# A change to a kernel

A Trainium2 kernel in Tile for eight cores. Each change is traced through the code before it is run; then its result is given, and at the end why.

## The inputs

From the reference program:

~~~python
D_MODEL = 1024
BATCH = 1
SEQ = 512
DEPTH = 1
CHUNK = 64
N_MEM = 256
HEAD_DIM = 64
FOX_HEADS = 8
CHUNK_HEADS = 8
FOX_WIDTH = FOX_HEADS * HEAD_DIM
CHUNK_WIDTH = CHUNK_HEADS * HEAD_DIM
IN_COLS = 3 * FOX_WIDTH + FOX_HEADS + 3 * CHUNK_WIDTH
Q_BLOCK = 128
LEFT_CHUNKS = 8
REL_CLIP = 128
NUM_REL = CHUNK + REL_CLIP
MEM_HEADS = 4
MEM_HEAD_DIM = D_MODEL // MEM_HEADS
D_FF = -(-8 * D_MODEL // 768) * 256
EPS = 1e-6
NEG_INF = -1e30
kernel_name = "hybrid_fox_chunkrel_memxattn_block"
_drawn_inputs = setup_float32
def setup_float32(seed: int = 0) -> dict:
    key = jax.random.key(0)
    ks = jax.random.split(key, 24)
    def nrm(k, shape, scale):
        return scale * jax.random.normal(k, shape, jnp.float32)
    def gain(k, n):
        return 1.0 + nrm(k, (DEPTH, n), 0.05)
    s_d = D_MODEL ** -0.5
    w_in = jnp.concatenate([
        nrm(ks[0], (DEPTH, D_MODEL, 3 * FOX_WIDTH), s_d),
        nrm(ks[1], (DEPTH, D_MODEL, FOX_HEADS), 0.1 * s_d),
        nrm(ks[2], (DEPTH, D_MODEL, 3 * CHUNK_WIDTH), s_d),
    ], axis=-1)
    b_fgate = jnp.linspace(3.0, 7.0, FOX_HEADS)[None, :] + nrm(ks[3], (DEPTH, FOX_HEADS), 0.3)
    return {
        "x": jax.random.normal(ks[4], (BATCH, SEQ, D_MODEL), jnp.float32),
        "mem": jax.random.normal(ks[5], (BATCH, N_MEM, D_MODEL), jnp.float32),
        "g_mix_pre": gain(ks[6], D_MODEL),
        "w_in": w_in,
        "b_fgate": b_fgate,
        "rel_bias": nrm(ks[7], (DEPTH, CHUNK_HEADS, NUM_REL), 0.5),
        "g_fox_out": gain(ks[8], FOX_WIDTH),
        "g_chunk_out": gain(ks[9], CHUNK_WIDTH),
        "w_out": nrm(ks[10], (DEPTH, D_MODEL, D_MODEL), s_d),
        "g_mix_post": gain(ks[11], D_MODEL),
        "g_mem_pre": gain(ks[12], D_MODEL),
        "g_mem_kv": gain(ks[13], D_MODEL),
        "w_mem_q": nrm(ks[14], (DEPTH, D_MODEL, D_MODEL), s_d),
        "w_mem_kv": nrm(ks[15], (DEPTH, D_MODEL, 2 * D_MODEL), s_d),
        "w_mem_o": nrm(ks[16], (DEPTH, D_MODEL, D_MODEL), s_d),
        "g_mem_post": gain(ks[17], D_MODEL),
        "g_ffn_pre": gain(ks[18], D_MODEL),
        "w_gate_up": nrm(ks[19], (DEPTH, D_MODEL, 2 * D_FF), s_d),
        "w_down": nrm(ks[20], (DEPTH, D_FF, D_MODEL), D_FF ** -0.5),
        "g_ffn_post": gain(ks[21], D_MODEL),
    }
def setup_float32(seed=0):
    import zlib
    import numpy as np
    out = dict(_drawn_inputs(seed))
    spreads = {}
    factors = {}
    for name, (base, spread) in spreads.items():
        noise = np.random.default_rng([zlib.crc32(name.encode()), seed]).standard_normal(out[name].shape)
        drawn = base * np.exp(spread * noise) if base else spread * noise
        out[name] = __import__('jax').numpy.asarray(drawn.astype(out[name].dtype))
    for name, factor in factors.items():
        out[name] = (out[name] * factor).astype(out[name].dtype)
    return out
def setup_inputs():
    return {k: jnp.asarray(v).astype(jnp.bfloat16) for k, v in setup_float32(0).items()}
~~~

## The kernel

This version passes the check below. Parts that the changes do not touch are left out, as marked.

~~~python
import concourse.bass as bass
from concourse import mybir
BF = mybir.dt.bfloat16
F32 = mybir.dt.float32
ACT = mybir.ActivationFunctionType
OP = mybir.AluOpType
AX = mybir.AxisListType
NEG = -1e30
EPS = 1e-6
GROUPS = [list(range(8))]
SYNC = mybir.DependencyInfo(mybir.DependencyClass.Sync, mybir.DependencyReason.DATA)
def input_shard_spec():
    return {
        "mem": (None, "hbm", None),
        "w_mem_q": (None, None, ("core_a", "core_b")),
        "w_mem_o": (None, ("core_a", "core_b"), None),
    }
def kernel(tc, ins, outs):
    nc = tc.nc
    out = outs[0]
    V, S, T, P, G = nc.vector, nc.scalar, nc.tensor, nc.sync, nc.gpsimd
    def after(dma, inst):
        tc.add_manual_dep(dma.ins, inst.ins.name, SYNC, reason="hold a bulk load back")
    with (
        tc.manual_schedule(),
        tc.tile_pool(name="w", bufs=1) as wp,
        tc.tile_pool(name="rot", bufs=2) as rp,
        tc.tile_pool(name="att", bufs=4) as tp8,
        tc.tile_pool(name="dram", bufs=1, space=bass.MemoryType.DRAM) as dp,
        tc.tile_pool(name="psS", bufs=4, space=bass.MemoryType.PSUM) as pS,
        tc.tile_pool(name="psM", bufs=3, space=bass.MemoryType.PSUM) as pM,
        tc.tile_pool(name="psW", bufs=1, space=bass.MemoryType.PSUM) as pW,
    ):
        pools = {"S": pS, "M": pM, "W": pW}
        def ps(tag="M", shape=(128, 512), dt=F32):
            return pools[tag].tile(list(shape), dt, tag="ps" + tag, name="ps" + tag)
        ecm = tc.tile_pool(name="early", bufs=1)
        ep = ecm.__enter__()
        ident = wp.tile([128, 128], BF, name="ident")
        V.memset(ident[:], 0.0)
        fk = wp.tile([128, 2], F32, name="fk")
        V.memset(fk[:, 0:1], 1.0)
        V.memset(fk[:, 1:2], 0.0)
        ones = wp.tile([128, 512], BF, name="ones")
        V.memset(ones[:], 1.0)
        jrev = wp.tile([128, 128], BF, name="jrev")
        V.memset(jrev[:], 0.0)
        triu = wp.tile([128, 128], BF, name="triu")
# ... lines 49 to 55 stand in the diff
            epsb[n] = wp.tile([128, 1], F32, name=f"eps{n}")
            V.memset(epsb[n][:], n * EPS)
        pair = wp.tile([128, 128], F32, name="pair")
        V.memset(pair[:], 0.0)
        mfl = wp.tile([128, 256], F32, name="mfl")
        V.memset(mfl[:], 0.0)
        nlf = wp.tile([128, 8, 2], BF, name="nlf")
        V.memset(nlf[:], 0.0)
        nlo = wp.tile([128, 8, 2], BF, name="nlo")
        V.memset(nlo[:], 0.0)
        hl = wp.tile([128, 4, 64], BF, name="hl")
        V.memset(hl[:], 0.0)
# ... lines 68 to 76 stand in the diff
        h0 = (gpid % 4) * 2
# ... lines 78 to 128 stand in the diff
        wk = ep.tile([128, 8, 256], BF, name="wk")
# ... lines 130 to 156 stand in the diff
        vpid = nc.vector.partition_id()
        flag = wp.tile([128, 1], F32, name="flag")
# ... lines 159 to 177 stand in the diff
        mT = ep.tile([128, 8, 128], BF, name="mT")
        wqT = ep.tile([128, 2, 1024], BF, name="wqT")
        kvT = ep.tile([128, 4, 128], BF, name="kvT")
        am = wp.tile([128, 8, 128], BF, name="am")
        bm = wp.tile([128, 1024], BF, name="bm")
        def mem_t():
            t = ps("M", (128, 1024), BF)
            for k in range(8):
                T.transpose(t[:, k * 128:k * 128 + 128], mems[:, k * 128:k * 128 + 128], ident[:])
            S.copy(mT[:].rearrange("p a b -> p (a b)"), t[:])
        def mem_wq(d):
            t = ps("M", (128, 1024), BF)
            for k in range(8):
                T.transpose(t[:, k * 128:k * 128 + 128], wq[:, k, d * 128:d * 128 + 128], ident[:])
            if d == 0:
                S.copy(wqT[:, d, :], t[:])
            else:
# ... lines 195 to 339 stand in the diff
            t = ps("M", (128, 1024), BF)
            for h in range(2):
# ... lines 342 to 362 stand in the diff
                kt = b * 4 + k
                for d in range(2):
                    T.matmul(t[:, k * 128:k * 128 + 128], lhsT=wqT[:, d, kt * 128:kt * 128 + 128], rhs=kvT[:, d, :], start=(d == 0), stop=(d == 1))
            V.tensor_tensor(out=am[:, b * 4:b * 4 + 4, :], in0=t[:].rearrange("p (a b) -> p a b", a=4),
                            in1=gm16[:, b * 4:b * 4 + 4].unsqueeze(2).to_broadcast([128, 4, 128]), op=OP.mult)
        def mem_b(n):
            t = ps("M")
# ... lines 370 to 415 stand in the diff
            return ap.rearrange("p (a b) -> p a b", a=8)
        def gb(g):
            return g.unsqueeze(2).to_broadcast([128, 8, 64])
        def rstd(src_sq, name, dt=F32):
            t = ps("M")
            for k in range(8):
                T.matmul(t[:, 0:64], lhsT=ones[:, 0:128], rhs=src_sq[:, k * 64:k * 64 + 64], start=(k == 0), stop=(k == 7))
            l = rp.tile([128, 64], F32, name="rstdl")
            S.activation(out=l[:], in_=t[:, 0:64], func=ACT.Ln, bias=epsb[1024][:])
            r = wp.tile([128, 64], dt, name=name)
            S.activation(out=r[:], in_=l[:], func=ACT.Exp, scale=-0.5)
            return r
        def rbb(r):
            return r[:].unsqueeze(1).to_broadcast([128, 8, 64])
        def proj64(w, rhs):
            t = ps("S")
            for c in range(8):
                for k in range(8):
                    T.matmul(t[:, c * 64:c * 64 + 64], lhsT=w[:, k, c * 128:c * 128 + 128], rhs=rhs(k), start=(k == 0), stop=(k == 7))
            return t
        def post(y, g, res, name, nwarm):
            sq = wp.tile([128, 512], BF, name="post_sq")
            S.activation(out=sq[:], in_=y[:], func=ACT.Square)
            yg = wp.tile([128, 512], BF, name="post_yg")
            V.tensor_tensor(out=r8(yg[:]), in0=r8(y[:]), in1=gb(g), op=OP.mult)
            r = rstd(sq, name + "r", BF)
            if nwarm:
                warm(sq[:, 0:128], nwarm)
            u = wp.tile([128, 512], BF, name="post_u")
            V.tensor_tensor(out=r8(u[:]), in0=r8(yg[:]), in1=rbb(r), op=OP.mult)
# ... lines 446 to 460 stand in the diff
            mem_a(0)
            mem_a(1)
            osq = wp.tile([128, 512], BF, name="post_sq")
            S.activation(out=osq[:], in_=of, func=ACT.Square)
# ... lines 465 to 471 stand in the diff
                T.matmul(t[:, (k // 4) * 64:(k // 4) * 64 + 64], lhsT=ones[:, 0:128], rhs=osq[:, k * 64:k * 64 + 64], start=(k % 4 == 0), stop=(k % 4 == 3))
            ro = wp.tile([128, 128], F32, name="ro")
            isqrt(ro[:], t[:, 0:128], 512)
            mem_kv(1)
            onr = rp.tile([128, 512], BF, name="tmpb")
            for b in range(2):
                V.tensor_tensor(out=onr[:, b * 256:b * 256 + 256].rearrange("p (a b) -> p a b", a=4), in0=og[:, b * 256:b * 256 + 256].rearrange("p (a b) -> p a b", a=4),
                                in1=ro[:, b * 64:b * 64 + 64].unsqueeze(1).to_broadcast([128, 4, 64]), op=OP.mult)
            mix = proj64(wout, lambda k: onr[:, k * 64:k * 64 + 64])
            x1 = post(mix, gpo, xTo, "p1", 0)
            mem_b(0)
            bcopy = mem_b(1)
            incb = cc.remote_dma_broadcast_einops(ball[:], bm[:], remote_sem=cc.sems[1], repeat="R p f -> S p R f")
            cc.wait_inc(cc.sems[0], inca, acquire=[aall[:]])
            cc.wait_inc(cc.sems[1], incb, acquire=[ball[:]])
        gpp = ps("M")
        for q in range(4):
            T.matmul(gpp[32 * q:32 * q + 32, 0:256], lhsT=ones[0:1, 0:32], rhs=gprow[:, 256 * q:256 * q + 256], start=True, stop=True, tile_position=(0, 32 * q))
        gpost = wp.tile([128, 256], BF, name="gpost")
        S.activation(out=gpost[:], in_=gpp[:, 0:256], func=ACT.Copy, scale=32.0)
        ecm.__exit__(None, None, None)
# ... lines 493 to 497 left out
        wdr = ins["w_down"][0]
        hold = P.dma_start(out=wg[:], in_=wgu[:, :, bass.ds(pid * 352, 352)])
        after(hold, bcopy)
        P.dma_start(out=wu[:], in_=wgu[:, :, bass.ds(pid * 352 + 2816, 352)])
        P.dma_start(out=wd[:, 0:2, :], in_=wdr[bass.ds(pid * 352, 256), :].rearrange("(k p) c -> p k c", p=128))
        P.dma_start(out=wd[0:96, 2, :], in_=wdr[bass.ds(pid * 352 + 256, 96), :])
        gcomb = wp.tile([128, 8], F32, name="gcomb")
        G.tensor_tensor(out=gcomb[:], in0=gmpo, in1=gfpre, op=OP.mult)
        x1g = wp.tile([128, 512], BF, name="x1g")
        G.tensor_tensor(out=r8(x1g[:]), in0=r8(x1[:]), in1=gb(gfpre), op=OP.mult)
        x1q = wp.tile([128, 512], BF, name="post_sq")
        V.tensor_tensor(out=x1q[:], in0=x1[:], in1=x1[:], op=OP.mult)
        sc = ps("S")
        r2p = ps("M")
        def sc_mm(k):
            for h in range(2):
                T.matmul(sc[64 * h:64 * h + 64, :], lhsT=x1[:, k * 64:k * 64 + 64],
# ... lines 515 to 517 left out
        for k in range(8):
            for h in range(2):
                T.matmul(r2p[64 * h:64 * h + 64, 0:1], lhsT=x1q[:, k * 64:k * 64 + 64], rhs=ones[:, 0:1], start=(k == 0), stop=(k == 7))
        for k in range(4, 8):
            sc_mm(k)
        warm(x1q[:, 0:128], 7)
        r2 = wp.tile([128, 1], F32, name="r2")
        isqrt(r2[:], r2p[:, 0:1], 1024)
# ... lines 526 to 528 left out
        pe = rp.tile([128, 512], BF, name="tmpa")
        pn = rp.tile([128, 512], BF, name="tmpb")
        rzz = wp.tile([128, 2], F32, name="rzz")
        ptp = ps("M", (128, 1024), BF)
        pT = wp.tile([128, 4, 128], BF, name="pT")
        V.tensor_reduce(out=mx[:], in_=sc[:].rearrange("p (a b) -> p a b", a=2), axis=AX.X, op=OP.max, negate=True)
        V.tensor_scalar(out=nb[:], in0=mx[:], scalar1=r2[:], scalar2=None, op0=OP.mult)
        for a in range(2):
            cs = slice(a * 256, a * 256 + 256)
            S.activation(out=pe[:, cs], in_=sc[:, cs], func=ACT.Exp, scale=r2[:], bias=nb[:, a:a + 1], accum_out=zz[:, a:a + 1])
        for a in range(2):
# ... lines 540 to 542 left out
            for b in range(2 * a, 2 * a + 2):
                T.transpose(ptp[:, b * 128:b * 128 + 128], pn[:, b * 128:b * 128 + 128], ident[:])
            V.tensor_copy(pT[:, 2 * a:2 * a + 2, :].rearrange("p a b -> p (a b)"), ptp[:, cs])
            if a == 0:
                warm(pn[:, 0:128], 2)
        ca = ps("S")
        for a in range(2):
            for c in range(8):
                for b in (2 * a, 2 * a + 1):
                    for h in range(2):
                        T.matmul(ca[:, c * 64:c * 64 + 64], lhsT=ball[:, b + 4 * h, c * 128:c * 128 + 128], rhs=pT[:, b, 64 * h:64 * h + 64],
                                 start=(a == 0 and c == 0 and b == 0 and h == 0), stop=True, skip_group_check=True)
# ... lines 555 to 557 left out
        with tc.collective(replica_groups=GROUPS, shared_outs=[hA[:], hB[:], r3a[:]], sems=3) as cc:
            sq = wp.tile([128, 512], BF, name="post_sq")
            S.activation(out=sq[:], in_=ca[:], func=ACT.Square)
# ... lines 561 to 563 left out
            warm(sq[:, 0:128], 6)
            xg = rp.tile([128, 512], BF, name="tmpa")
            incs = []
            for b, dst in enumerate((hA, hB)):
                hs = slice(256 * b, 256 * b + 256)
                u = rp.tile([128, 256], BF, name="hu")
                V.tensor_tensor(out=u[:].rearrange("p (a b) -> p a b", a=4), in0=ygg[:, hs].rearrange("p (a b) -> p a b", a=4),
                                in1=rr[:].unsqueeze(1).to_broadcast([128, 4, 64]), op=OP.mult)
                V.tensor_tensor(out=xg[:, hs], in0=u[:], in1=x1g[:, hs], op=OP.add)
                incs.append(cc.remote_dma_broadcast_einops(dst[:], xg[:, hs], remote_sem=cc.sems[b], repeat="R p f -> S p R f"))
            yg = wp.tile([128, 512], BF, name="post_u")
            V.tensor_tensor(out=r8(yg[:]), in0=r8(ca[:]), in1=gb(gmpo), op=OP.mult)
            V.tensor_tensor(out=r8(yg[:]), in0=r8(yg[:]), in1=rbb(rr), op=OP.mult)
            x2 = wp.tile([128, 512], BF, name="p2x")
            V.tensor_tensor(out=x2[:], in0=yg[:], in1=x1[:], op=OP.add)
            x2q = wp.tile([128, 512], BF, name="post_sq")
            V.tensor_tensor(out=x2q[:], in0=x2[:], in1=x2[:], op=OP.mult)
            warm(xg[:, 0:128], 7)
            r3 = rstd(x2q, "r3")
            S.preload_act_table_set("silu_and_others")
            incs.append(cc.remote_dma_broadcast_einops(r3a[:], r3[:], remote_sem=cc.sems[2], repeat="R p f -> S p R f"))
# ... lines 585 to 588 left out
        xb = ps("M", (128, 1024), BF)
        for th in range(2):
            for c in range(8):
                q = c // 2
                T.transpose(xb[32 * q:32 * q + 32, th * 256 + (c % 2) * 128:th * 256 + (c % 2) * 128 + 128], x2[:, c * 64 + th * 32:c * 64 + th * 32 + 32], ident[:], tile_position=(0, 32 * q))
        x2r = lp.tile([128, 512], BF, name="x2r")
        S.copy(x2r[:], xb[:, 0:512])
# ... lines 596 to 598 left out
        def gu(t3, which, k0):
            n = 128 if t3 < 2 else 96
            if k0 == 0:
                accs[t3, which] = ps("S" if t3 < 2 else "M")
            a, w = accs[t3, which], (wg, wu)[which]
            for k in range(k0, k0 + 4):
                T.matmul(a[0:n, :], lhsT=w[:, k, t3 * 128:t3 * 128 + n], rhs=ht[k][0][:, :, ht[k][1] * 64:ht[k][1] * 64 + 64], start=(k == 0), stop=(k == 7))
        def gate_out(t3):
            n = 128 if t3 < 2 else 96
            gs = rp.tile([128, 512], F32, name="gs")
            V.tensor_tensor(out=gs[0:n, :], in0=accs[t3, 0][0:n, :], in1=r3f[0:n, :], op=OP.mult)
            sg = rp.tile([128, 512], BF, name="sg")
            S.activation(out=sg[0:n, :], in_=gs[0:n, :], func=ACT.Silu)
            sr = rp.tile([128, 512], F32, name="sr")
            G.tensor_tensor(out=sr[0:n, :], in0=sg[0:n, :], in1=r3f[0:n, :], op=OP.mult)
# ... lines 614 to 633 left out
        S.preload_act_table_set("natural_log_exp_and_others")
# ... lines 635 to 638 left out
        with tc.collective(replica_groups=GROUPS, shared_outs=[p_[:] for p_ in precs] + [f_[:] for f_ in fall], sems=6) as cc:
            incs = []
            def down_mm(t, c, e, th, t3s):
                for t3 in t3s:
                    n = 128 if t3 < 2 else 96
                    T.matmul(t[:, e * 256:e * 256 + 256], lhsT=wd[0:n, t3, c * 128:c * 128 + 128], rhs=actv[0:n, t3, :, th * 32:th * 32 + 32],
                             start=(t3 == 0 and e == 0), stop=True, skip_group_check=True)
            def down(th, pc):
                part = lp.tile([128, 8, 4, 32], BF, name=f"part{th}{pc}")
                ts = [ps("S"), ps("S")]
# ... lines 649 to 653 left out
                for b in range(2):
                    for e in range(2):
                        down_mm(ts[b], pc * 4 + b * 2 + e, e, th, (2,) if th == 0 and pc == 0 else range(3))
                    o = part[:, :, 2 * b:2 * b + 2, :]
# ... lines 658 to 660 left out
                    else:
                        S.copy(o, tv)
                i = th * 2 + pc
                incs.append(cc.remote_dma_broadcast_einops(precs[i][:].rearrange("p r b f -> p r (b f)"), part[:].rearrange("p s b f -> p s (b f)"), remote_sem=cc.sems[i], rearrange="R p S f -> S p R f"))
            def reduce(y, th, pc):
                for r in range(8):
                    for e in range(2):
                        for q in (2 * pc, 2 * pc + 1):
                            T.matmul(y[32 * q:32 * q + 32, e * 128:e * 128 + 128], lhsT=precs[th * 2 + pc][:, r, (q % 2) * 2 + e, :], rhs=ident[:],
                                     start=(r == 0 and e == 0), stop=True, skip_group_check=True, tile_position=(0, 32 * q))
            fins = {}
            def final_a(y, th):
                yj = rp.tile([128, 256], BF, name="yj")
                yss = rp.tile([128, 1], F32, name="yss")
                S.activation(out=yj[:], in_=y[:, 0:256], func=ACT.Square, accum_out=yss[:])
                yg = rp.tile([128, 256], F32, name="yg")
                V.tensor_tensor(out=yg[:], in0=y[:, 0:256], in1=gpost[:], op=OP.mult)
                fins[th] = (yss, yg)
            def final_b(th):
                yss, yg = fins[th]
                yp = ps("M")
                T.matmul(yp[:, 0:1], lhsT=pair[:], rhs=yss[:], start=True, stop=True)
                yr = rp.tile([128, 1], F32, name="yr")
                isqrt(yr[:], yp[:, 0:1], 1024)
                fin = rp.tile([128, 256], BF, name="fin")
                V.scalar_tensor_tensor(out=fin[:], in0=yg[:], scalar=yr[:], in1=x2r[:, th * 256:th * 256 + 256], op0=OP.mult, op1=OP.add)
# ... lines 687 to 696 left out
            y0 = ps("M")
# ... lines 698 to 704 left out
            y1 = ps("M")
# ... lines 706 to 713 left out
~~~

## The check

Each version is built for the chip and then run in the instruction-level simulator with its race detector on. The run must end, and the outputs must be finite and agree with the reference within bounds. A version can fail by a data race, a semaphore race, a deadlock, NaN or inf, wrong values, a read of memory that it has not written, or a refusal by the build. The simulator fills memory that was never written with NaN and refuses most reads of bytes that still belong to an earlier tile. Tile gives a tile its slot at its first write; tiles of one tag take their slots in the order in which the code first writes them, while other ready work may be reordered; a deadlock over slots is found when the kernel is built. The race detector takes semaphore waits and drains, with what follows from them, as order. Queue order serves between TensorE's matmuls and transposes, except in the row-tile case below; on another engine it does not order a compute instruction's write after an earlier compute instruction's read, whatever the distance. It also counts as data races, when nothing orders them, two engines on one PSUM bank and 32-partition quadrant, reads included; two matmuls from different row tiles of one tiling mode into one bank and quadrant; and two Pool instructions in which different Q7 cores both read or both write the same 16 partitions, the cores being counted from each operand's start partition. A wait on an engine's compute instruction covers its earlier compute instructions. Most reads of SBUF or PSUM bytes last written under another tensor's name are refused, padding included.

## Change 1, to the kernel above

~~~diff
--- before.py
+++ after.py
@@ -49,7 +49,7 @@
         V.memset(triu[:], 1.0)
         mk = wp.tile([128, 128], F32, name="mk")
         V.memset(mk[:], 0.0)
-        onesf = wp.tile([128, 128], F32, name="onesf")
+        onesf = wp.tile([128, 1], F32, name="onesf")
         V.memset(onesf[:], 1.0)
         epsb = {}
         for n in (512, 1024):
@@ -68,9 +68,11 @@
         G.affine_select(out=ident[:], in_=ident[:], compare_op=OP.not_equal, fill=1.0, base=0,
                         pattern=[[-1, 128]], channel_multiplier=1)
         x = ins["x"][0]
-        xt = []
         grow = wp.tile([64, 128], BF, name="grow")
         S.dma_start(out=grow[0:8, :], in_=ins["g_mix_pre"][0].rearrange("(k p) -> k p", p=128))
+        bfb = wp.tile([128, 8], BF, name="bfb")
+        S.dma_start(out=bfb[:], in_=ins["b_fgate"][0:1, :].to_broadcast([128, 8]))
+        S.preload_act_table_set("natural_log_exp_and_others")
         rb = ins["rel_bias"][0]
         extd = dp.tile([2, 384], BF, name="extd")
         gpid = nc.gpsimd.partition_id()
@@ -78,51 +80,45 @@
         G.dma_start(out=extd[:, 64:256], in_=rb[bass.ds(h0, 2), :])
         G.dma_start(out=extd[:, 0:64], in_=rb[bass.ds(h0, 2), 0:64])
         G.dma_start(out=extd[:, 256:384].unsqueeze(2), in_=rb[bass.ds(h0, 2), 191:192].unsqueeze(1).to_broadcast([2, 128, 1]))
-        G.affine_select(out=triu[:], in_=triu[:], compare_op=OP.is_ge, fill=0.0, base=0,
-                        pattern=[[1, 128]], channel_multiplier=-1)
+        farb = wp.tile([128, 2, 1], BF, name="farb")
+        G.dma_start(out=farb[:], in_=rb[bass.ds(h0, 2), 191:192].unsqueeze(0).to_broadcast([128, 2, 1]))
         G.affine_select(out=mk[:], in_=mk[:], compare_op=OP.is_ge, fill=NEG, base=0,
                         pattern=[[1, 128]], channel_multiplier=-1)
+        gate0 = G.affine_select(out=triu[:], in_=triu[:], compare_op=OP.is_ge, fill=0.0, base=0,
+                                pattern=[[1, 128]], channel_multiplier=-1)
+        G.affine_select(out=jrev[:], in_=jrev[:], compare_op=OP.not_equal, fill=1.0, base=-127,
+                        pattern=[[1, 128]], channel_multiplier=1)
+        def load_g(n, nm, rows=8):
+            G.dma_start(out=grow[n:n + rows, :], in_=ins[nm][0].rearrange("(k p) -> k p", p=128))
+        load_g(16, "g_mem_pre")
+        load_g(40, "g_fox_out", 4)
+        load_g(44, "g_chunk_out", 4)
+        load_g(8, "g_mix_post")
         hank = wp.tile([128, 2, 256], BF, name="hank")
         ea = extd[:]
         G.dma_start(out=hank[:], in_=bass.AP(tensor=ea.tensor, offset=ea.offset, ap=[[1, 128], [384, 2], [1, 256]]))
-        def load_g(n, nm, rows=8):
-            G.dma_start(out=grow[n:n + rows, :], in_=ins[nm][0].rearrange("(k p) -> k p", p=128))
-        gkrow = wp.tile([8, 128], BF, name="gkrow")
-        G.dma_start(out=gkrow[:], in_=ins["g_mem_kv"][0].rearrange("(k p) -> k p", p=128))
-        gate1 = G.affine_select(out=jrev[:], in_=jrev[:], compare_op=OP.not_equal, fill=1.0, base=-127,
-                                pattern=[[1, 128]], channel_multiplier=1)
-        load_g(24, "g_mem_kv")
-        load_g(16, "g_mem_pre")
-        load_g(48, "g_fox_out", 4)
-        load_g(52, "g_chunk_out", 4)
-        load_g(8, "g_mix_post")
-        load_g(32, "g_mem_post")
-        load_g(40, "g_ffn_pre")
-        gate2 = G.affine_select(out=pair[:], in_=pair[:], compare_op=OP.not_equal, fill=1.0, base=0,
+        gate1 = G.affine_select(out=pair[:], in_=pair[:], compare_op=OP.not_equal, fill=1.0, base=0,
                                 pattern=[[-1, 128]], channel_multiplier=1)
-        S.preload_act_table_set("natural_log_exp_and_others")
-        for i in range(4):
-            t = ep.tile([128, 1024], BF, name=f"x{i}")
-            if i == 2:
-                pid = nc.sync.partition_id()
-            P.dma_start(out=t[:], in_=x[i * 128:(i + 1) * 128, :])
-            xt.append(t)
+        gkvb = ep.tile([128, 1024], BF, name="gkvb")
+        G.dma_start(out=gkvb[:], in_=ins["g_mem_kv"][0:1, :].to_broadcast([128, 1024]))
+        load_g(24, "g_mem_post")
+        load_g(32, "g_ffn_pre")
+        xt = [ep.tile([128, 1024], BF, name=f"x{i}") for i in range(4)]
         win = ins["w_in"][0].rearrange("(k p) c -> p k c", p=128)
-        cb = pid * 128 + (pid // 4) * 1032
         wf = wp.tile([128, 8, 2], BF, name="wf")
         wv = ep.tile([128, 8, 128], BF, name="wv")
         wqm = ep.tile([128, 8, 128], BF, name="wqm")
         wkm = ep.tile([128, 8, 128], BF, name="wkm")
+        mem = ep.tile([128, 1024], BF, name="mem")
+        for i in range(3):
+            P.dma_start(out=xt[i][:], in_=x[i * 128:(i + 1) * 128, :])
+        pid = nc.sync.partition_id()
+        cb = pid * 128 + (pid // 4) * 1032
+        P.dma_start(out=wf[:], in_=win[:, :, bass.ds((pid % 4) * 2 + 1536, 2)])
+        P.dma_start(out=xt[3][:], in_=x[384:512, :])
         P.dma_start(out=wqm[:], in_=win[:, :, bass.ds(cb, 128)])
-        P.dma_start(out=wf[:], in_=win[:, :, bass.ds((pid % 4) * 2 + 1536, 2)])
-        P.dma_start(out=wkm[:], in_=win[:, :, bass.ds(cb + 512, 128)])
-        bfb = wp.tile([128, 2], BF, name="bfb")
-        ph = (pid % 4) * 2
-        P.dma_start(out=bfb[:], in_=ins["b_fgate"][0:1, bass.ds(ph, 2)].to_broadcast([128, 2]))
-        farb = wp.tile([128, 2, 1], BF, name="farb")
-        P.dma_start(out=farb[:], in_=rb[bass.ds(ph, 2), 191:192].unsqueeze(0).to_broadcast([128, 2, 1]))
-        mem = ep.tile([128, 1024], BF, name="mem")
-        P.dma_start(out=mem[:], in_=ins["mem"][0])
+        after(P.dma_start(out=wkm[:], in_=win[:, :, bass.ds(cb + 512, 128)]), gate0)
+        after(P.dma_start(out=mem[:], in_=ins["mem"][0]), gate1)
         P.dma_start(out=wv[:], in_=win[:, :, bass.ds(cb + 1024, 128)])
         hd = pid // 2
         wkv = ins["w_mem_kv"][0].rearrange("(k p) c -> p k c", p=128)
@@ -130,27 +126,25 @@
         wvm = ep.tile([128, 8, 256], BF, name="wvm")
         wq = ep.tile([128, 8, 256], BF, name="wq")
         wo = ep.tile([128, 2, 1024], BF, name="wo")
-        after(P.dma_start(out=wq[:], in_=ins["w_mem_q"][0].rearrange("(k p) c -> p k c", p=128)), gate1)
+        P.dma_start(out=wq[:], in_=ins["w_mem_q"][0].rearrange("(k p) c -> p k c", p=128))
         P.dma_start(out=wk[:], in_=wkv[:, :, bass.ds(hd * 256, 256)])
-        after(P.dma_start(out=wvm[:], in_=wkv[:, :, bass.ds(hd * 256 + 1024, 256)]), gate2)
-        P.dma_start(out=wo[:], in_=ins["w_mem_o"][0].rearrange("(k p) c -> p k c", p=128))
         xown = ep.tile([64, 1024], BF, name="xown")
         P.dma_start(out=xown[:], in_=x[bass.ds(pid * 64, 64), :])
         wout = wp.tile([128, 8, 1024], BF, name="wout")
         wor = ins["w_out"][0].rearrange("(k p) c -> p k c", p=128)
-        for k in range(0, 8, 2):
+        for k in range(0, 4, 2):
             P.dma_start(out=wout[:, k:k + 2, :], in_=wor[:, k:k + 2, :])
         wgu = ins["w_gate_up"][0].rearrange("(k p) c -> p k c", p=128)
         def warm(dep, n):
             w = ps("W")
             for _ in range(n):
-                T.matmul(w[:, :], lhsT=dep, rhs=ones[:], start=True, stop=True)
+                T.matmul(w[0:dep.shape[-1], :], lhsT=dep, rhs=ones[:], start=True, stop=True)
         def isqrt(o, i, n):
             S.activation(out=o, in_=i, func=ACT.Ln, bias=epsb[n][:])
             return S.activation(out=o, in_=o, func=ACT.Exp, scale=-0.5)
         warm(ones[:, 0:128], 3)
         gT = wp.tile([128, 56], F32, name="gT")
-        gmix, gpo, gmp, gkv, gmpo, gfpre, goc = [gT[:, 8 * n:8 * n + 8] for n in range(7)]
+        gmix, gpo, gmp, gmpo, gfpre, goc = [gT[:, 8 * n:8 * n + 8] for n in range(6)]
         gps = ps("M", (128, 1024), BF)
         T.transpose(gps[:, 0:8], grow[0:8, :], ident[0:8, 0:8])
         V.tensor_scalar(out=gmix, in0=gps[:, 0:8], scalar1=32.0, scalar2=None, op0=OP.mult)
@@ -159,19 +153,44 @@
         V.tensor_copy(flag[:], fk[:, bass.ds(vpid // 4, 1)])
         nflag = wp.tile([128, 1], F32, name="nflag")
         V.tensor_scalar(out=nflag[:], in0=flag[:], scalar1=-1.0, scalar2=1.0, op0=OP.mult, op1=OP.add)
+        negf = wp.tile([128, 1], F32, name="negf")
+        V.tensor_scalar(out=negf[:], in0=flag[:], scalar1=-1.0, scalar2=None, op0=OP.mult)
+        bff = wp.tile([128, 2], F32, name="bff")
+        V.tensor_copy(bff[:], bfb[:, bass.ds((vpid % 4) * 2, 2)])
         hT = ep.tile([128, 8, 512], BF, name="hT")
         ss = wp.tile([128, 4], F32, name="ss")
         rx = wp.tile([128, 4], F32, name="rx")
+        def xpose(i, ks):
+            t = ps("S", (128, 1024), BF)
+            for k in ks:
+                T.transpose(t[:, k * 128:k * 128 + 128], xt[i][:, k * 128:k * 128 + 128], ident[:])
+            return t
+        def xout(i, t, ks):
+            k0, n = ks[0], len(ks)
+            V.tensor_copy(hT[:, k0:k0 + n, i * 128:i * 128 + 128], t[:, k0 * 128:k0 * 128 + n * 128].rearrange("p (a b) -> p a b", a=n))
+        fps = ps("M")
+        def gate_mm(i):
+            for k in range(8):
+                T.matmul(fps[:, 2 * i:2 * i + 2], lhsT=hT[:, k, i * 128:i * 128 + 128], rhs=wf[:, k, :], start=(k == 0), stop=(k == 7))
         for i in range(4):
             junk = rp.tile([128, 1024], BF, name="junk")
             S.activation(out=junk[:], in_=xt[i][:], func=ACT.Square, accum_out=ss[:, i:i + 1])
-            t = ps("S", (128, 1024), BF)
-            for k in range(8):
-                T.transpose(t[:, k * 128:k * 128 + 128], xt[i][:, k * 128:k * 128 + 128], ident[:])
+        for i in range(3):
+            t = xpose(i, range(8))
             warm(xt[i][:, 0:128], 1)
-            V.tensor_copy(hT[:, :, i * 128:i * 128 + 128], t[:].rearrange("p (a b) -> p a b", a=8))
+            if i == 2:
+                V.tensor_tensor(out=wf[:], in0=wf[:], in1=gmix.unsqueeze(2).to_broadcast([128, 8, 2]), op=OP.mult)
+                V.tensor_scalar(out=mfl[:, 0:128], in0=mk[:], scalar1=flag[:], scalar2=None, op0=OP.mult)
+            xout(i, t, range(8))
+        for i in range(3):
+            gate_mm(i)
+        warm(wf[:].rearrange("p a b -> p (a b)"), 2)
+        t0 = xpose(3, range(4))
+        t1 = xpose(3, range(4, 8))
+        xout(3, t0, range(4))
+        xout(3, t1, range(4, 8))
         isqrt(rx[:], ss[:], 1024)
-        V.tensor_scalar(out=mfl[:, 0:128], in0=mk[:], scalar1=flag[:], scalar2=None, op0=OP.mult)
+        gate_mm(3)
         mss = wp.tile([128, 1], F32, name="mss")
         mr = wp.tile([128, 1], F32, name="mr")
         mems = ep.tile([128, 1024], BF, name="mems")
@@ -195,145 +214,131 @@
                 V.tensor_copy(wqT[:, d, :], t[:])
         qT = wp.tile([128, 512], BF, name="qT")
         kT = wp.tile([128, 512], BF, name="kT")
-        for k in range(4):
-            V.tensor_scalar(out=wqm[:, k, :], in0=wqm[:, k, :], scalar1=gmix[:, k:k + 1], scalar2=None, op0=OP.mult)
-            S.activation(out=wqm[:, k + 4, :], in_=wqm[:, k + 4, :], func=ACT.Copy, scale=gmix[:, k + 4:k + 5])
-        V.tensor_tensor(out=wf[:], in0=wf[:], in1=gmix.unsqueeze(2).to_broadcast([128, 8, 2]), op=OP.mult)
-        G.tensor_tensor(out=wv[:], in0=wv[:], in1=gmix.unsqueeze(2).to_broadcast([128, 8, 128]), op=OP.mult)
-        fps = ps("M")
+        def scale_v(w, ks):
+            for k in ks:
+                V.tensor_scalar(out=w[:, k, :], in0=w[:, k, :], scalar1=gmix[:, k:k + 1], scalar2=None, op0=OP.mult)
+        def scale_s(w, ks):
+            for k in ks:
+                S.activation(out=w[:, k, :], in_=w[:, k, :], func=ACT.Copy, scale=gmix[:, k:k + 1])
         qp, kp = ps("S"), ps("S")
         def q_mm(k):
             T.matmul(qp[:], lhsT=wqm[:, k, :], rhs=hT[:, k, :], start=(k == 0), stop=(k == 7))
         def k_mm(k):
             T.matmul(kp[:], lhsT=wkm[:, k, :], rhs=hT[:, k, :], start=(k == 0), stop=(k == 7))
-        warm(hT[:, 0, 384:512], 1)
-        for k in range(4):
-            q_mm(k)
-        for i in range(4):
-            for k in range(8):
-                T.matmul(fps[:, 2 * i:2 * i + 2], lhsT=hT[:, k, i * 128:i * 128 + 128], rhs=wf[:, k, :], start=(k == 0), stop=(k == 7))
         rhl = wp.tile([128, 2, 4], BF, name="rhl")
+        fl = wp.tile([128, 4, 2], F32, name="fl")
+        z = wp.tile([128, 4, 2], F32, name="z")
+        az = wp.tile([128, 4, 2], F32, name="az")
+        lz = wp.tile([128, 4, 2], F32, name="lz")
+        nl = wp.tile([128, 4, 2], F32, name="nl")
+        scale_v(wqm, (0, 1))
+        V.tensor_tensor(out=fl[:], in0=fps[:, 0:8].rearrange("p (a b) -> p a b", a=4), in1=rx[:].unsqueeze(2).to_broadcast([128, 4, 2]), op=OP.mult)
+        V.tensor_tensor(out=z[:], in0=fl[:], in1=bff[:].unsqueeze(1).to_broadcast([128, 4, 2]), op=OP.add)
+        V.scalar_tensor_tensor(out=az[:], in0=z[:], scalar=-1.0, in1=z[:], op0=OP.mult, op1=OP.max)
         V.tensor_copy(rhl[:, 0, :], rx[:])
         V.tensor_tensor(out=rhl[:, 1, :], in0=rx[:], in1=rhl[:, 0, :], op=OP.subtract)
-        fl = wp.tile([128, 4, 2], F32, name="fl")
-        V.tensor_tensor(out=fl[:], in0=fps[:, 0:8].rearrange("p (a b) -> p a b", a=4), in1=rx[:].unsqueeze(2).to_broadcast([128, 4, 2]), op=OP.mult)
-        for k in range(4, 8):
+        scale_v(wqm, (2, 3))
+        scale_s(wqm, (4, 5))
+        S.activation(out=lz[:], in_=az[:], func=ACT.Exp, scale=-1.0)
+        S.activation(out=lz[:], in_=lz[:], func=ACT.Ln, bias=onesf[:, 0:1])
+        scale_s(wqm, (6, 7))
+        for k in range(4):
             q_mm(k)
         rbp = ps("M")
         for i in range(4):
             for b in range(2):
                 T.matmul(rbp[:, i * 128:i * 128 + 128], lhsT=rhl[:, b, i:i + 1].to_broadcast([128, 128]), rhs=ident[:], start=(b == 0), stop=(b == 1))
-        for k in range(4):
-            V.tensor_scalar(out=wkm[:, k, :], in0=wkm[:, k, :], scalar1=gmix[:, k:k + 1], scalar2=None, op0=OP.mult)
-        bff = wp.tile([128, 2], F32, name="bff")
-        V.tensor_copy(bff[:], bfb[:])
-        z = wp.tile([128, 4, 2], F32, name="z")
-        V.tensor_tensor(out=z[:], in0=fl[:], in1=bff[:].unsqueeze(1).to_broadcast([128, 4, 2]), op=OP.add)
-        az = wp.tile([128, 4, 2], F32, name="az")
-        V.scalar_tensor_tensor(out=az[:], in0=z[:], scalar=-1.0, in1=z[:], op0=OP.mult, op1=OP.max)
-        for k in range(4, 8):
-            S.activation(out=wkm[:, k, :], in_=wkm[:, k, :], func=ACT.Copy, scale=gmix[:, k:k + 1])
-        lz = wp.tile([128, 4, 2], F32, name="lz")
-        S.activation(out=lz[:], in_=az[:], func=ACT.Exp, scale=-1.0)
-        S.activation(out=lz[:], in_=lz[:], func=ACT.Ln, bias=onesf[:, 0:1])
         rbc = wp.tile([128, 512], F32, name="rbc")
         S.copy(rbc[:], rbp[:])
-        nfar = wp.tile([128, 2], F32, name="nfar")
-        V.tensor_scalar(out=nfar[:], in0=farb[:].rearrange("p a b -> p (a b)"), scalar1=nflag[:], scalar2=-1.0, op0=OP.mult, op1=OP.mult)
-        mfh = wp.tile([128, 2, 256], F32, name="mfh")
-        for h in range(2):
-            V.tensor_scalar(out=mfh[:, h, :], in0=mfl[:], scalar1=nfar[:, h:h + 1], scalar2=None, op0=OP.add)
-        V.memset(mfh[64:128, :, 0:64], NEG)
-        nl = wp.tile([128, 4, 2], F32, name="nl")
+        for k in range(4, 8):
+            q_mm(k)
         V.scalar_tensor_tensor(out=nl[:], in0=z[:], scalar=0.0, in1=lz[:], op0=OP.min, op1=OP.subtract)
-        V.tensor_scalar(out=nl[:], in0=nl[:], scalar1=flag[:], scalar2=-1.0, op0=OP.mult, op1=OP.mult)
-        V.tensor_copy(nlf[:, 4:8, :], nl[:])
-        V.tensor_tensor(out=nlo[:, 4:8, :], in0=nl[:], in1=nlf[:, 4:8, :], op=OP.subtract)
-        V.scalar_tensor_tensor(out=qT[:], in0=qp[:], scalar=0.125, in1=rbc[:], op0=OP.mult, op1=OP.mult)
-        for k in range(4):
-            k_mm(k)
+        V.tensor_scalar(out=nlf[:, 4:8, :], in0=nl[:], scalar1=negf[:], scalar2=None, op0=OP.mult)
+        V.scalar_tensor_tensor(out=nlo[:, 4:8, :], in0=nl[:], scalar=negf[:], in1=nlf[:, 4:8, :], op0=OP.mult, op1=OP.subtract)
         cps = ps("M")
         for j in range(4):
             for src in (nlf, nlo):
                 T.matmul(cps[:, 0:8], lhsT=triu[:] if j == 0 else ones[:, 0:128], rhs=src[:, 4 - j:8 - j, :], start=(j == 0 and src is nlf), stop=(j == 3 and src is nlo))
-        for k in range(4, 6):
-            k_mm(k)
+        scale_v(wkm, range(4))
+        scale_s(wkm, range(4, 8))
         c3 = cps[:, 0:8].rearrange("p (a b) -> p a b", a=4)
         hlv = hl[:].rearrange("p a (h b) -> p a h b", h=2)
         V.tensor_copy(hlv[:, :, :, 0], c3)
         V.tensor_tensor(out=hlv[:, :, :, 1], in0=c3, in1=hlv[:, :, :, 0], op=OP.subtract)
-        mj = rp.tile([128, 1024], BF, name="junk")
-        S.activation(out=mj[:], in_=mem[:], func=ACT.Square, accum_out=mss[:])
-        isqrt(mr[:], mss[:], 1024)
+        nfar = wp.tile([128, 2], F32, name="nfar")
+        G.tensor_scalar(out=nfar[:], in0=farb[:].rearrange("p a b -> p (a b)"), scalar1=nflag[:], scalar2=-1.0, op0=OP.mult, op1=OP.mult)
+        mfh = wp.tile([128, 2, 256], F32, name="mfh")
+        for h in range(2):
+            G.tensor_scalar(out=mfh[:, h, :], in0=mfl[:], scalar1=nfar[:, h:h + 1], scalar2=None, op0=OP.add)
+        G.memset(mfh[64:128, :, 0:64], NEG)
+        for k in range(4):
+            k_mm(k)
         bps = ps("M")
         T.matmul(bps[:], lhsT=jrev[:], rhs=hank[:].rearrange("p a b -> p (a b)"), start=True, stop=True)
         rps = ps("M")
         for i in range(4):
             T.matmul(rps[0:64, i * 128:i * 128 + 128], lhsT=hl[:, i, :], rhs=ident[:], start=True, stop=True)
-        for k in range(6, 8):
-            k_mm(k)
         crow = wp.tile([64, 512], BF, name="crow")
         S.copy(crow[:], rps[0:64, :])
+        for k in range(4, 8):
+            k_mm(k)
+        V.scalar_tensor_tensor(out=qT[:], in0=qp[:], scalar=0.125, in1=rbc[:], op0=OP.mult, op1=OP.mult)
         biasT = wp.tile([128, 2, 256], BF, name="biasT")
         V.scalar_tensor_tensor(out=biasT[:].rearrange("p a b -> p (a b)"), in0=bps[:], scalar=nflag[:], in1=mfh[:].rearrange("p a b -> p (a b)"), op0=OP.mult, op1=OP.add)
         V.tensor_tensor(out=kT[:], in0=kp[:], in1=rbc[:], op=OP.mult)
-        V.tensor_scalar(out=mems[:], in0=mem[:], scalar1=mr[:], scalar2=None, op0=OP.mult)
-        gps2 = ps("W", (128, 1024), BF)
-        T.transpose(gps2[:, 56:64], gkrow[:], ident[0:8, 0:8])
-        V.tensor_scalar(out=gkv, in0=gps2[:, 56:64], scalar1=32.0, scalar2=None, op0=OP.mult)
+        mj = rp.tile([128, 1024], BF, name="junk")
+        S.activation(out=mj[:], in_=mem[:], func=ACT.Square, accum_out=mss[:])
+        isqrt(mr[:], mss[:], 1024)
+        scale_v(wv, range(4, 8))
+        G.tensor_tensor(out=wv[:, 0:4, :], in0=wv[:, 0:4, :], in1=gmix[:, 0:4].unsqueeze(2).to_broadcast([128, 4, 128]), op=OP.mult)
+        G.tensor_tensor(out=gkvb[:], in0=mem[:], in1=gkvb[:], op=OP.mult)
+        G.tensor_scalar(out=mems[:], in0=gkvb[:], scalar1=mr[:], scalar2=None, op0=OP.mult)
         gm16 = wp.tile([128, 8], F32, name="gm16")
         vv = wp.tile([128, 4, 128], BF, name="vv")
-        vt = ps("M")
         def vproj(i0):
-            for i in range(i0, i0 + 2):
+            vt = ps("M")
+            for i in range(2):
                 for k in range(8):
-                    T.matmul(vt[:, i * 128:i * 128 + 128], lhsT=hT[:, k, i * 128:i * 128 + 128], rhs=wv[:, k, :], start=(k == 0), stop=(k == 7))
-        def vout(i0):
-            for i in range(i0, i0 + 2):
-                S.activation(out=vv[:, i, :], in_=vt[:, i * 128:i * 128 + 128], func=ACT.Copy, scale=rx[:, i:i + 1])
+                    T.matmul(vt[:, i * 128:i * 128 + 128], lhsT=hT[:, k, (i0 + i) * 128:(i0 + i) * 128 + 128], rhs=wv[:, k, :], start=(k == 0), stop=(k == 7))
+            return vt
+        def vout(i0, vt):
+            for i in range(2):
+                S.activation(out=vv[:, i0 + i, :], in_=vt[:, i * 128:i * 128 + 128], func=ACT.Copy, scale=rx[:, i0 + i:i0 + i + 1])
         oT = wp.tile([128, 512], BF, name="oT")
-        pes, pts = {}, {}
-        def scores(i, part=None):
-            if part != 1:
-                scores_mm(i)
-            if part != 0:
-                scores_sm(i)
-        sps = {}
-        def scores_mm(i):
+        sps, pes, pts, rzs = {}, {}, {}, {}
+        def scores(i):
             q0, w = i * 128, (i + 1) * 128
-            sp = [ps("S"), ps("S")]
+            if i > 1:
+                sp = [ps("S")[:, 0:w] for _ in range(2)]
+                full = None
+            else:
+                full = ps("S")
+                sp = [full[:, h * w:h * w + w] for h in range(2)]
             for h in range(2):
-                T.matmul(sp[h][:, 0:w], lhsT=ones[32 * h:32 * h + 2, 0:128], rhs=crow[32 * h:32 * h + 2, 0:w], start=True, stop=True)
-            for h in range(2):
+                T.matmul(sp[h], lhsT=ones[32 * h:32 * h + 2, 0:128], rhs=crow[32 * h:32 * h + 2, 0:w], start=(full is None or h == 0), stop=True, skip_group_check=True)
                 if i > 0:
                     T.matmul(sp[h][:, q0 - 128:q0], lhsT=biasT[:, h, 128:256], rhs=ident[:], start=False, stop=True, skip_group_check=True)
                 T.matmul(sp[h][:, q0:w], lhsT=biasT[:, h, 0:128], rhs=ident[:], start=False, stop=True, skip_group_check=True)
-            for h in range(2):
                 hp = slice(64 * h, 64 * h + 64)
-                T.matmul(sp[h][:, 0:w], lhsT=qT[hp, q0:w], rhs=kT[hp, 0:w], start=False, stop=True, skip_group_check=True)
-            sps[i] = sp
-        def scores_sm(i):
-            sp, w = sps[i], (i + 1) * 128
+                T.matmul(sp[h], lhsT=qT[hp, q0:w], rhs=kT[hp, 0:w], start=False, stop=True, skip_group_check=True)
+            sps[i] = (sp, full)
+        def softmax(i):
+            (sp, full), w = sps[i], (i + 1) * 128
             nm = tp8.tile([128, 2], F32, name="nm")
             zs = tp8.tile([128, 2], F32, name="zs")
             pe = [tp8.tile([128, 512], BF, name=f"pe{h}") for h in range(2)]
+            if full is not None:
+                V.tensor_reduce(out=nm[:], in_=full[:, 0:2 * w].rearrange("p (a b) -> p a b", a=2), axis=AX.X, op=OP.max, negate=True)
             for h in range(2):
-                V.tensor_reduce(out=nm[:, h:h + 1], in_=sp[h][:, 0:w], axis=AX.X, op=OP.max, negate=True)
-                S.activation(out=pe[h][:, 0:w], in_=sp[h][:, 0:w], func=ACT.Exp, bias=nm[:, h:h + 1], accum_out=zs[:, h:h + 1])
+                if full is None:
+                    V.tensor_reduce(out=nm[:, h:h + 1], in_=sp[h], axis=AX.X, op=OP.max, negate=True)
+                S.activation(out=pe[h][:, 0:w], in_=sp[h], func=ACT.Exp, bias=nm[:, h:h + 1], accum_out=zs[:, h:h + 1])
             pes[i] = (pe, zs)
-        rzs = {}
         def zrec(i):
             rz = tp8.tile([128, 2], BF, name="rz")
             with nc.allow_low_precision(reason="the factor is rounded like the probabilities it scales"):
                 V.reciprocal(out=rz[:], in_=pes[i][1][:])
             rzs[i] = rz
-        def zbc(i):
-            t = ps("M")
-            for h in range(2):
-                T.matmul(t[64 * h:64 * h + 64, 0:128], lhsT=rzs[i][:, h:h + 1].to_broadcast([128, 64]), rhs=ident[:], start=True, stop=True)
-            rzb = tp8.tile([128, 128], F32, name="rzb")
-            S.copy(rzb[:], t[:, 0:128])
-            return rzb
         def flip(i):
             w = (i + 1) * 128
             pt = tp8.tile([128, 2, 512], BF, name="pt")
@@ -342,21 +347,28 @@
                 for j in range(i + 1):
                     cs = slice(h * w + j * 128, h * w + j * 128 + 128)
                     T.transpose(t[:, cs], pes[i][0][h][:, j * 128:j * 128 + 128], ident[:])
+            pts[i] = (pt, t)
+        def flip_out(i):
+            w = (i + 1) * 128
+            pt, t = pts[i]
             V.tensor_copy(pt[:, :, 0:w], t[:, 0:2 * w].rearrange("p (a b) -> p a b", a=2))
-            pts[i] = pt
-        def pv(i, rzb):
+        def pv(i):
             q0, w = i * 128, (i + 1) * 128
             o = ps("M")
+            for h in range(2):
+                T.matmul(o[64 * h:64 * h + 64, 128:256], lhsT=rzs[i][:, h:h + 1].to_broadcast([128, 64]), rhs=ident[:], start=True, stop=True, skip_group_check=True)
+            rzb = tp8.tile([128, 128], F32, name="rzb")
+            S.copy(rzb[:], o[:, 128:256])
             for j in range(i + 1):
                 for h in range(2):
-                    T.matmul(o[64 * h:64 * h + 64, 0:128], lhsT=vv[:, j, 64 * h:64 * h + 64], rhs=pts[i][:, h, j * 128:j * 128 + 128], start=(j == 0), stop=(j == i))
-            V.tensor_tensor(out=oT[:, q0:w], in0=o[:, 0:128], in1=rzb[:], op=OP.mult)
+                    T.matmul(o[64 * h:64 * h + 64, 0:128], lhsT=vv[:, j, 64 * h:64 * h + 64], rhs=pts[i][0][:, h, j * 128:j * 128 + 128], start=(j == 0), stop=(j == i), skip_group_check=True)
+            return V.tensor_tensor(out=oT[:, q0:w], in0=o[:, 0:128], in1=rzb[:], op=OP.mult)
         def mem_kv(s):
             t = ps("M")
             for d in range(2):
                 for k in range(8):
                     T.matmul(t[:, d * 128:d * 128 + 128], lhsT=(wk, wvm)[s][:, k, d * 128:d * 128 + 128], rhs=mT[:, k, :], start=(k == 0), stop=(k == 7))
-            S.copy(kvT[:, 2 * s:2 * s + 2, :].rearrange("p a b -> p (a b)"), t[:, 0:256])
+            S.activation(out=kvT[:, 2 * s:2 * s + 2, :].rearrange("p a b -> p (a b)"), in_=t[:, 0:256], func=ACT.Copy, scale=32.0)
         def mem_a(b):
             t = ps("M")
             for k in range(4):
@@ -370,46 +382,48 @@
             for d in range(2):
                 T.matmul(t[:], lhsT=kvT[:, 2 + d, :], rhs=wo[:, d, n * 512:n * 512 + 512], start=(d == 0), stop=(d == 1))
             return S.copy(bm[:, n * 512:n * 512 + 512], t[:])
-        scores(3)
-        scores(2)
-        vproj(0)
-        for w_ in (wk, wvm):
-            G.tensor_tensor(out=w_[:], in0=w_[:], in1=gkv.unsqueeze(2).to_broadcast([128, 8, 256]), op=OP.mult)
-        gprow = wp.tile([1, 1024], BF, name="gprow")
-        G.dma_start(out=gprow[:], in_=ins["g_ffn_post"][:, :])
-        for b in (32, -32, 64, -64, 96, -96):
-            G.affine_select(out=pair[:], in_=pair[:], compare_op=OP.not_equal, fill=1.0, base=b,
-                            pattern=[[-1, 128]], channel_multiplier=1)
-        zrec(3)
-        flip(3)
-        scores(1, 0)
-        vproj(2)
-        vout(0)
-        flip(2)
-        z3 = zbc(3)
-        mem_t()
-        scores(1, 1)
-        vout(2)
-        zrec(2)
-        pv(3, z3)
-        scores(0)
-        z2 = zbc(2)
-        zrec(1)
-        flip(1)
-        pv(2, z2)
-        zrec(0)
-        mem_kv(0)
-        z1 = zbc(1)
-        flip(0)
-        z0 = zbc(0)
-        pv(1, z1)
-        mem_wq(0)
-        pv(0, z0)
         orecv = wp.tile([128, 8, 64], BF, name="orecv")
         with tc.collective(replica_groups=GROUPS, shared_outs=[orecv[:]], sems=1) as cc:
             (sem,) = cc.sems
+            scores(3)
+            scores(2)
+            v0 = vproj(0)
+            softmax(3)
+            v2 = vproj(2)
+            vout(0, v0)
+            softmax(2)
+            vout(2, v2)
+            scores(1)
+            zrec(3)
+            flip(3)
+            flip_out(3)
+            softmax(1)
+            scores(0)
+            zrec(2)
+            flip(2)
+            flip_out(2)
+            softmax(0)
+            pv(3)
+            zrec(1)
+            flip(1)
+            flip_out(1)
+            pv(2)
+            zrec(0)
+            flip(0)
+            flip_out(0)
+            pv(1)
+            gate2 = pv(0)
             inc = cc.remote_dma_broadcast_einops(orecv[:], oT[:].rearrange("p (s f) -> p s f", s=8), remote_sem=sem, rearrange="R p S f -> S p R f")
+            gprow = wp.tile([1, 1024], BF, name="gprow")
+            G.dma_start(out=gprow[:], in_=ins["g_ffn_post"][:, :])
+            for b in (32, -32, 64, -64, 96, -96):
+                G.affine_select(out=pair[:], in_=pair[:], compare_op=OP.not_equal, fill=1.0, base=b,
+                                pattern=[[-1, 128]], channel_multiplier=1)
             cc.wait_inc(sem, inc, acquire=[orecv[:]])
+        after(P.dma_start(out=wout[:, 4:6, :], in_=wor[:, 4:6, :]), gate2)
+        P.dma_start(out=wout[:, 6:8, :], in_=wor[:, 6:8, :])
+        P.dma_start(out=wvm[:], in_=wkv[:, :, bass.ds(hd * 256 + 1024, 256)])
+        P.dma_start(out=wo[:], in_=ins["w_mem_o"][0].rearrange("(k p) c -> p k c", p=128))
         aall = wp.tile([128, 8, 8, 128], BF, name="aall")
         ball = wp.tile([128, 8, 1024], BF, name="ball")
         def r8(ap):
@@ -446,15 +460,18 @@
             xn = wp.tile([128, 512], BF, name=name + "x")
             V.tensor_tensor(out=xn[:], in0=u[:], in1=res[:], op=OP.add)
             return xn
+        mem_t()
+        mem_wq(0)
         mem_wq(1)
+        mem_kv(0)
         t = ps("S", (128, 1024), BF)
         for k in range(8):
             T.transpose(t[:, k * 64:k * 64 + 64], xown[:, k * 128:k * 128 + 128], ident[0:64, 0:64])
         gps3 = ps("W", (128, 1024), BF)
-        T.transpose(gps3[:, 0:56], grow[0:56, :], ident[0:56, 0:56])
+        T.transpose(gps3[:, 0:48], grow[0:48, :], ident[0:48, 0:48])
         xTo = wp.tile([128, 512], BF, name="xTo")
         V.tensor_scalar(out=gT[:, 8:24], in0=gps3[:, 8:24], scalar1=32.0, scalar2=None, op0=OP.mult)
-        V.tensor_scalar(out=goc, in0=gps3[:, 48:56], scalar1=float(512 ** 0.5), scalar2=None, op0=OP.mult)
+        V.tensor_scalar(out=goc, in0=gps3[:, 40:48], scalar1=float(512 ** 0.5), scalar2=None, op0=OP.mult)
         V.tensor_scalar(out=gm16[:], in0=gmp, scalar1=1.0 / 16, scalar2=None, op0=OP.mult)
         of = orecv[:].rearrange("p a b -> p (a b)")
         with tc.collective(replica_groups=GROUPS, shared_outs=[aall[:], ball[:]], sems=2, stream="w") as cc:
@@ -465,7 +482,7 @@
             og = rp.tile([128, 512], BF, name="tmpa")
             G.tensor_tensor(out=r8(og[:]), in0=orecv[:], in1=gb(goc), op=OP.mult)
             inca = cc.remote_dma_broadcast_einops(aall[:].rearrange("p r k s -> p r (k s)"), am[:].rearrange("p k s -> p (k s)"), remote_sem=cc.sems[0], repeat="R p f -> S p R f")
-            V.tensor_scalar(out=gT[:, 32:48], in0=gps3[:, 32:48], scalar1=32.0, scalar2=None, op0=OP.mult)
+            V.tensor_scalar(out=gT[:, 24:40], in0=gps3[:, 24:40], scalar1=32.0, scalar2=None, op0=OP.mult)
             V.tensor_copy(xTo[:], t[:, 0:512])
             t = ps("S")
             for k in range(8):
~~~

### Trace

1. The diff, in order.
- `onesf` shrinks to [128,1].
- `bfb` becomes [128,8], loaded on the ScalarE queue. `farb` moves to the Pool queue. `grow` rows are renumbered, and `gkrow` gives way to `gkvb` [128,1024].
- The x, wf, wqm, wkm and mem loads are reordered, with gates `gate0` and `gate1`. Two `wout` slices, `wvm` and `wo` move behind the first collective.
- `warm` writes `w[0:dep.shape[-1], :]`. `gT` keeps six groups of eight.
- The x transposes become `xpose`/`xout` (tag psS). `fps` (psM) is written earlier by `gate_mm`.
- Weight scaling is split over V, S and G. `negf` replaces the flag arithmetic. `nfar`, `mfh` and its memset move from V to G.
- `mems` is now mem times gkvb times mr, with a scale of 32 in `mem_kv`.
- `scores` puts both heads of i = 0 and 1 in one psS bank. `flip_out` is split from `flip`, and `pv` puts the reciprocal broadcast and the product in one psM bank.
- The attention code moves inside the first collective. `mem_t`, `mem_wq(0)` and `mem_kv(0)` move after it.

2. Gains. The rows loaded are 0:8, 8:16 (`g_mix_post`), 16:24, 24:32 (`g_mem_post`), 32:40 (`g_ffn_pre`), 40:44 and 44:48. `T.transpose(gps3[:, 0:48], grow[0:48, :], ...)` reads exactly these rows. The slices are gmix 0, gpo 8, gmp 16, gmpo 24, gfpre 32 and goc 40, and the writes `gT[:, 8:24]`, `gT[:, 24:40]` and goc match them. No row is unwritten.

3. `onesf[:, 0:1]` is the only printed use, so one column serves. `bff` takes columns (vpid % 4)*2 onward of eight, at most 6:8, which is in bounds.

4. Gate path. `wf` is scaled at i == 2, before `gate_mm(0)`. Each `gate_mm(i)` is a closed group on columns 2i:2i+2. The later start flags clear bits and not data, and no earlier group is still open. `xpose(3, range(4))` fills columns 0:512 and `xout` reads 0:512; the second pair uses 512:1024. Nothing unwritten is read.

5. Signs. Before: nl = -(flag)(min(z,0) - lz). Now `nlf` = nl*negf with negf = -flag, and `nlo` = nl*negf - nlf. The value is the same.

6. psS slots: xpose 0, 1, 2 take s0, s1, s2; t0 takes s3, t1 s0, qp s1, kp s2. scores(3) takes s3 and s0, freed by `xout`. scores(2) takes s1 and s2, freed by the qT and kT writes, which are issued earlier. scores(1) takes a slot that softmax(3) frees, and scores(0) the next. There is no cycle. psM: gps, fps, rbp, then cps, bps, rps, v0, v2, flip. Each earlier reader is issued before the write that needs its slot.

7. Shared score bank. i = 1: w = 256, h = 0 covers columns 0:256 and h = 1 covers 256:512. The start flag is set only at h = 0 and clears the bank's bits on all four quadrants. At h = 1 the first matmul finds clear bits and overwrites, and the rest accumulate. The values are right.

8. Does the shared bank mix row tiles? `ones[32 * h:32 * h + 2, ...]` uses 32-row tile 0 and then 1, and `qT[hp, ...]` uses 64-row tile 0 and then 1, all into one bank on every quadrant. Formerly each head had its own bank. Between the two matmuls of either mode stands at least one full-array matmul (`biasT`, K = 128) in the same bank: at i = 0 the order is ones0, bias0, qk0, ones1, bias1, qk1. Queue order with a full-array matmul would chain the pair, if the detector follows such a chain. The Trainium skill's PSUM page says that writes from different row tiles of one mode into one bank and quadrant collide; it does not say whether a full-array matmul in between settles it. This remains an exposure.

9. `pv`. The broadcast goes to `o[..., 128:256]`, S copies it, and then the j loop starts in the same bank. Both are accesses to one tile and one bank by two engines, so they are serialized. The start at j = 0 clears bits only. Heads differ in output partitions (64h), which are column tiles with K = 128.

10. `mems`. `gkvb` is written by its DMA and then multiplied in place on Pool. The factor 32 arrives in `mem_kv`. All Pool operands are in SBUF. The transpose order mem_t, mem_kv(0) holds.

11. The Pool block moved from V:
`G.tensor_scalar(out=mfh[:, h, :], ...)` for h = 0 and 1, then `G.memset(mfh[64:128, :, 0:64], NEG)`.
In the tensor_scalar pair the operands start at partition 0, so partitions 64:80 belong to core 4, 80:96 to core 5, and so on up to core 7. The memset operand starts at partition 64, so counting from the start partition, core 0 writes 64:80, core 1 writes 80:96, core 2 writes 96:112 and core 3 writes 112:128. Different cores write the same 16 partitions in neighbouring Pool instructions.

12. Is there a wait between them? The bytes overlap (columns 0:64 of both heads), so a write-after-write edge may bring a semaphore wait before the memset. That could close this side. The Trainium skill's GPSIMD page states that consecutive Pool instructions are no barrier between the cores, so queue order alone does not.

13. The other side: what follows the memset on Pool? The next Pool instruction is `G.tensor_tensor(out=wv[:, 0:4, :], ...)`, starting at partition 0, where core 4 writes 64:80. Its inputs are `wv` (a DMA) and `gmix` (an early V write), and no byte of `mfh` is among them. No data dependency leads from the memset to it. The V reader of `mfh` (the `biasT` write) waits for the memset, but `wv[:, 0:4]` does not wait for that V instruction. `scale_v(wv, range(4, 8))` touches the other half of `wv` and adds no edge to the Pool multiply that is certain. So core 0 in the memset and core 4 in the multiply both write partitions 64:80 with nothing between them. By the check's core rule that is a data race.

14. Did the version before have this? There the memset was on V, and every printed Pool compute operand starts at partition 0, so each core kept its own 16 partitions. The exposure is new with this change.

15. Remaining places. `warm(wf..., 2)` gives M = 16 and writes `w[0:16, :]`, which nobody reads. The late `wvm`, `wo` and `wout` loads are tile writes whose matmul readers follow. `gprow` is written in the collective before `gpp`. Space grows by about 2 KiB for `gkvb`; the total cannot be formed from the printed lines.

16. Weighing. Values, slots and initialised bytes hold. The strongest fault is the Pool memset starting at partition 64, whose cores 0 to 3 write what cores 4 to 7 write in both neighbours, with no dependency to the one after it. The shared score bank with two row tiles is a second possible race of the same kind. Both would be reported as data races; the forecast is that the race detector stops the version at the Pool memset.

Verdict before the run: it fails with a data race (chance of passing: 27 in 100).

### Result

The version failed with a data race.

~~~text
concourse.bass_interp.WorkerRaceCondition: Worker process crashed during simulation: 1 (exit code 1), 2 (exit code 1), 3 (exit code 1), 4 (exit code 1), 5 (exit code 1), 6 (exit code 1), 7 (exit code 1), 8 (exit code 1)
Worker 1 raised bass_rust.PsumBankConflict: PSUM bank conflict (core 0): PE WRITE(psS_525) and the earlier PE WRITE(psS_525) both use PSUM bank 1, partitions 0-31, and nothing orders them: the earlier instruction is PE instruction #318 and engine PE is only synchronized with PE instructions through #228. PSUM collision: two Tensor Engine matmuls from different row tiles (stationary operands at SBUF partitions 0 and 32, tiling mode 32x128) write the same PSUM bank quadrant (partitions 0-127 and 0-127) without ordering. The PE array runs different row tiles of one tiling mode concurrently; on tr [cut]
Prior Instruction I-526 :  PE Matmult wait:S[Activation_88]>=22 out=[dt.float32@psS_525_set:[[512, 128], [1, 256]]] in=[dt.bfloat16@crow_423_set:[[512, 2], [1, 256]], dt.bfloat16@ones_124_set:[[512, 2], [1, 128]]] start_tensor_calc=True stop_tensor_calc=True tile_size=(32, 128) tile_position=(0, 0) ldweights=False  layer=timed_kernel
Current Instruction I-530 :  PE Matmult out=[dt.float32@psS_525_set+256:[[512, 128], [1, 256]]] in=[dt.bfloat16@crow_423_set+16384:[[512, 2], [1, 256]], dt.bfloat16@ones_124_set+16384:[[512, 2], [1, 128]]] start_tensor_calc=False stop_tensor_calc=True tile_size=(32, 128) tile_position=(32, 0) ldweights=False  layer=timed_kernel
Prior Instruction Traceback:
File "kernel.py", line 396, in kernel
scores(1)
File "kernel.py", line 318, in scores
T.matmul(sp[h], lhsT=ones[32 * h:32 * h + 2, 0:128], rhs=crow[32 * h:32 * h + 2, 0:w], start=(full is None or h == 0), stop=True, skip_group_check=True)
~~~

## Trying a fix

Step 8 found this: in `scores(1)`, I-526 (h = 0, stationary partition 0) and I-530 (h = 1, partition 32) share `psS_525`, bank 1. The earlier is PE #318; the wait reaches only #228. The `qT` pair shares it too, so each head needs its own bank.

~~~diff
--- before.py
+++ after.py
@@ -309,12 +309,7 @@
         def scores(i):
             q0, w = i * 128, (i + 1) * 128
-            if i > 1:
-                sp = [ps("S")[:, 0:w] for _ in range(2)]
-                full = None
-            else:
-                full = ps("S")
-                sp = [full[:, h * w:h * w + w] for h in range(2)]
+            sp = [ps("S")[:, 0:w] for _ in range(2)]
             for h in range(2):
-                T.matmul(sp[h], lhsT=ones[32 * h:32 * h + 2, 0:128], rhs=crow[32 * h:32 * h + 2, 0:w], start=(full is None or h == 0), stop=True, skip_group_check=True)
+                T.matmul(sp[h], lhsT=ones[32 * h:32 * h + 2, 0:128], rhs=crow[32 * h:32 * h + 2, 0:w], start=True, stop=True, skip_group_check=True)
                 if i > 0:
                     T.matmul(sp[h][:, q0 - 128:q0], lhsT=biasT[:, h, 128:256], rhs=ident[:], start=False, stop=True, skip_group_check=True)
@@ -322,15 +317,12 @@
                 hp = slice(64 * h, 64 * h + 64)
                 T.matmul(sp[h], lhsT=qT[hp, q0:w], rhs=kT[hp, 0:w], start=False, stop=True, skip_group_check=True)
-            sps[i] = (sp, full)
+            sps[i] = sp
         def softmax(i):
-            (sp, full), w = sps[i], (i + 1) * 128
+            sp, w = sps[i], (i + 1) * 128
             nm = tp8.tile([128, 2], F32, name="nm")
             zs = tp8.tile([128, 2], F32, name="zs")
             pe = [tp8.tile([128, 512], BF, name=f"pe{h}") for h in range(2)]
-            if full is not None:
-                V.tensor_reduce(out=nm[:], in_=full[:, 0:2 * w].rearrange("p (a b) -> p a b", a=2), axis=AX.X, op=OP.max, negate=True)
             for h in range(2):
-                if full is None:
-                    V.tensor_reduce(out=nm[:, h:h + 1], in_=sp[h], axis=AX.X, op=OP.max, negate=True)
+                V.tensor_reduce(out=nm[:, h:h + 1], in_=sp[h], axis=AX.X, op=OP.max, negate=True)
                 S.activation(out=pe[h][:, 0:w], in_=sp[h], func=ACT.Exp, bias=nm[:, h:h + 1], accum_out=zs[:, h:h + 1])
             pes[i] = (pe, zs)
~~~

All four blocks now give each head its own bank, so no row-tile pair meets in one. The four psS slots suffice: `scores(1)` takes the two that `softmax(3)` frees, `scores(0)` the two of `softmax(2)`, both issued earlier. The Pool memset of step 13 stays: `vproj(0)` needs the Pool multiply of `wv` and precedes `scores(1)`, so the run likely passed that pair. The rewritten `pv` and the late loads after this point remain untested. Chance of passing: 77 in 100.

The patched version passed the check.

The run confirms that one bank per head clears the reported collision. It also passes the rewritten `pv`, the late loads and the kept Pool memset, which the forecast left open. The patch is a cure, though it was not run on a chip. It gives up the shared score bank for i = 0 and 1, and with it the single `tensor_reduce` over both heads. The printed lines show no other place to mend.

## Why change 1 failed

The rule that decides is in the stated check and on the Trainium skill's PSUM page: different row tiles of one mode may not write one bank and 32-partition quadrant unordered. Disjoint columns do not help, and the full-array `biasT` matmuls in between do not count as order. Before the change `sp = [ps("S"), ps("S")]` kept each head's row tile in its own bank. That page measures error 1004 for unordered writes of this kind; whether the matmuls in between would prevent it on a chip was not run.

The trace in hindsight. The forecast of a data race was right, but it ranked a wrong cause first. Step 8 held the true fault and left it as "This remains an exposure"; the message settles that doubt.

Step 13 is false where it says "with nothing between them" and "By the check's core rule that is a data race". The core rule is real, but the patched version keeps `G.memset(mfh[64:128, :, 0:64], NEG)` and the `wv[:, 0:4, :]` multiply unchanged and passes, so the check finds no unordered pair there. Which wait orders them is not shown in the printed code.

Step 16 is false where it says "Both would be reported as data races" and stops the run "at the Pool memset": the one reported is the shared score bank.

To carry over. When a change packs outputs that had separate PSUM banks into one, list the stationary operand's start partition and height for every matmul into it; two row tiles of one mode that write the same 32-partition quadrant of that bank need real synchronization, not merely a full-array matmul in between.
